# A change to a kernel

A Trainium2 kernel in raw Bass. Each change is traced through the code before it is run; then its result is given, and at the end why.

## The inputs

From the reference program:

~~~python
D_MODEL = 1024
BATCH = 1
SEQ = 256
DEPTH = 2
CHUNK = 64
Q_BLOCK = 128
N_A_LAYERS = DEPTH // 2
N_B_LAYERS = DEPTH - N_A_LAYERS
RWKV_HEAD = 64
RWKV_HEADS = D_MODEL // RWKV_HEAD
DECAY_LORA = 64
ICLR_LORA = 64
GATE_LORA = 160
LNX_EPS = 64e-5
MLA_HEADS = 16
QK_NOPE = 64
QK_ROPE = 32
V_HEAD = 64
Q_LORA = 384
KV_LORA = 256
ROPE_THETA = 10000.0
NEG_INF = -1e30
D_FF = 2816
CONV_W = 3
NORM_EPS = 1e-6
DEPTH_2 = 1
GRID_W = 64
HEAD_DIM = 64
N_Q_HEADS = 8
N_KV_HEADS = 2
Q_PER_KV = N_Q_HEADS // N_KV_HEADS
ATTN_WIDTH = N_Q_HEADS * HEAD_DIM
KV_WIDTH = N_KV_HEADS * HEAD_DIM
AXIAL_DIM = HEAD_DIM // 2
SSD_D_INNER = D_MODEL
SSD_HEADDIM = 64
SSD_HEADS = SSD_D_INNER // SSD_HEADDIM
SSD_GROUPS = 2
SSD_HEADS_PER_GROUP = SSD_HEADS // SSD_GROUPS
SSD_STATE = 128
CONV_K = 5
CHUNK_2 = 128
CONV_CH = SSD_D_INNER + 2 * SSD_GROUPS * SSD_STATE
N_BRANCH = 2
D_FF_2 = ((8 * D_MODEL // 3 + 255) // 256) * 256
EPS = 1e-6
D_IN_PROJ = sum(IN_SPLITS)
def setup_inputs(seed=0):
    out = dict(first_inputs(seed))
    for name, value in second_inputs(seed + 1).items():
        if name != "x":
            out[name + "_2"] = value
    return out
def setup_inputs(seed=0):
    import zlib
    import numpy as np
    out = dict(_drawn_inputs(seed))
    spreads = {}
    factors = {'ffn_conv_b': 5.386,
     'a_w1': 7.915,
     'a_w2': 8.0,
     'q_norm_2': 8.0,
     'k_norm_2': 8.0,
     'conv_b_2': 4.352,
     'd_skip_2': 2.769,
     'norm2_post_2': 2.875,
     'ssd_norm_2': 2.872}
    for name, (base, spread) in spreads.items():
        noise = np.random.default_rng([zlib.crc32(name.encode()), seed]).standard_normal(out[name].shape)
        drawn = base * np.exp(spread * noise) if base else spread * noise
        out[name] = __import__('jax').numpy.asarray(drawn.astype(out[name].dtype))
    for name, factor in factors.items():
        out[name] = (out[name] * factor).astype(out[name].dtype)
    return out
~~~

## The kernel

This version passes the check below. Parts that the changes do not touch are left out, as marked.

~~~python
from contextlib import ExitStack
import numpy as np
import concourse.bass as bass
from concourse import mybir
F32 = mybir.dt.float32
F32R = mybir.dt.float32r
ALU = mybir.AluOpType
ACT = mybir.ActivationFunctionType
AX = mybir.AxisListType.X
P = 128
T = 256
NT = T // P
D = 1024
DC = D // P
HALF = 512
F = 2816
FC = F // P
H = 16
# ... lines 19 to 21 left out
QK = NOPE + ROPE
# ... lines 23 to 33 left out
NEG = -1e30
RING = 4
EARLY = 2
SLOT = 2048
# ... lines 38 to 49 left out
for _name, _n, _dmas in PLAN:
    FIRST[_name] = len(LANDED)
    for _ in range(_n):
# ... lines 53 to 55 left out
        SLOT_WIDTH.append(WIDTH.get(_name, SLOT))
# ... lines 57 to 68 left out
for _q, _tile in enumerate(ROW_TILES):
# ... lines 70 to 74 left out
def constants():
    s, t = np.arange(P)[:, None], np.arange(P)[None, :]
    tok = np.arange(T, dtype=np.float32)
    inv = (1.0 / (10000.0 ** (np.arange(0, ROPE, 2, dtype=np.float32) / ROPE))).astype(np.float32)
    ang = tok[:, None] * inv[None, :]
    c, sn = np.cos(ang), np.sin(ang)
    perm = np.zeros((P, P))
    cosT, sinT = np.zeros((P, T)), np.zeros((P, T))
    half = ROPE // 2
    for lo in range(0, P, ROPE):
        for i in range(half):
            perm[lo + half + i, lo + i] = 1
            perm[lo + i, lo + half + i] = 1
            cosT[lo + i] = cosT[lo + half + i] = c[:, i]
            sinT[lo + i], sinT[lo + half + i] = -sn[:, i], sn[:, i]
    kmask, qmask = np.zeros((P, T)), np.zeros((P, T))
# ... lines 91 to 96 stand in the diff
    axial = lambda a: a.reshape(NT, P, 32).transpose(1, 0, 2).reshape(P, -1)
    return {
        "ident": s == t, "after": s > t, "upto": s <= t, "before": s < t, "from": s >= t,
        "ones": np.ones((P, P)),
        "head_of": s // N == np.arange(2)[None, :], "perm": perm, "cosT": cosT, "sinT": sinT,
# ... lines 102 to 107 stand in the diff
for _k, _v in CONSTANTS.items():
    CONST_AT[_k] = _at
    _at += _v.shape[1]
CONST_W = _at
CONST_SB = CONST_AT["kmask"]
def build(nc, A, const_dram, out):
    with ExitStack() as ctx:
        def sb(name, shape, dtype=F32, stack=ctx):
            return stack.enter_context(nc.sbuf_tensor(name, shape, dtype))
        def sem(name):
            return ctx.enter_context(nc.semaphore(name))
        with ExitStack() as first:
            ring = sb("ring", [P, RING, SLOT], F32, first)
            arena = [sb(f"arena{i}", [P, n, SLOT], F32, first) for i, n in ARENA]
        ring12 = sb("ring12", [P, RING, SLOT], F32R)
        arena12 = [sb(f"arena12_{i}", [P, n, SLOT], F32R) for i, n in ARENA]
        x_sb = sb("x_sb", [P, NT, D])
        cst = sb("cst", [P, CONST_SB])
        cols = sb("cols", [P, 4 * P])
        gpost, gpre = sb("gpost", [P, D]), sb("gpre", [P, D])
        unread = sb("unread", [P, 2, HALF], mybir.dt.bfloat16)
        stat = sb("stat", [P, 704])
        bank = [ctx.enter_context(nc.psum_tensor(f"bank{i}", [P, HALF], F32)) for i in range(8)]
        stat_used = [0]
# ... lines 132 to 135 left out
        def const(name, lo=0, hi=None):
            w = CONSTANTS[name].shape[1]
            return cst[:, CONST_AT[name] + lo:CONST_AT[name] + (w if hi is None else hi)]
        def col(name, i):
            return cols[:, COL[name] + i:COL[name] + i + 1]
        def bufs(i, n, mem=arena):
            tensor = [m for m, (first, count) in zip(mem, ARENA) if first <= i < first + count][0]
            at = [i - first for first, count in ARENA if first <= i < first + count][0]
            return tensor[:, at:at + n, :].rearrange("p b s -> p (b s)")
        def buf(i, lo=0, hi=SLOT, mem=arena):
            return bufs(i, 1, mem)[:, lo:hi]
# ... lines 147 to 152 left out
        def spread(ap, shape):
            return ap.broadcast_to(shape)
        ident = const("ident")
        po_ss, po_var, po_rstd, pr_ss, pr_var, pr_rstd = (small(n) for n in (4, 2, 2, 4, 2, 2))
        minus_half = small(32)
        landed = [sem(f"landed{r}") for r in range(RING)]
        slot_done = sem("slot_done")
        hi_ready, split_ready = sem("hi_ready"), sem("split_ready")
        x_landed = [sem("x_landed0"), sem("x_landed1")]
        const_landed, rows_landed = sem("const_landed"), sem("rows_landed")
        cols_turned, cols_ready, consts_set = sem("cols_turned"), sem("cols_ready"), sem("consts_set")
        side_landed = sem("side_landed")
        gpost_landed, gpre_landed, kv_landed = (sem(n) for n in ("gpost_landed", "gpre_landed", "kv_landed"))
        x_updated, out_stored = sem("x_updated"), sem("out_stored")
        dve_step = sem("dve_step")
        rows_done, post_mul, post_ss, post_var, post_rstd, pre_ss, pre_var, pre_rstd, xn_ready = (
            sem(n) for n in ("rows_done", "post_mul", "post_ss", "post_var", "post_rstd", "pre_ss", "pre_var", "pre_rstd",
                             "xn_ready"))
        squared, var_ready, rstd_ready = (sem(n) for n in ("squared", "var_ready", "rstd_ready"))
        turned, turn_a, turn_v = sem("turned"), sem("turn_a"), sem("turn_v")
        conv_step, act_done, ffn_prod, ffn_hi, ffn_done = (
            sem(n) for n in ("conv_step", "ffn_act_done", "ffn_prod", "ffn_hi", "ffn_done"))
# ... lines 175 to 179 left out
        EARLY_HI = {FIRST[name] + s: i for name, at in HI_OF.items() for s, i in enumerate(at)}
# ... lines 181 to 206 left out
        def wide2(pe, first, nslots, act2, base, before=None, told=None, between=None, second=None):
# ... lines 208 to 228 left out
        def wide_rows(pe, first, order, act2, base, ahead_of, rows=None, told=None):
# ... lines 230 to 252 left out
        def turn_pe(src, base, a, ready=None):
# ... lines 254 to 276 left out
        def split_act(act, n, rounds_on=0):
            r, w = n % RING, SLOT_WIDTH[n]
            act.wait_ge(landed[r], LANDED[n] + rounds_on * 32)
            nc.scalar.activation(buf(hi_of(n), 0, w, arena12), ring[:, r, 0:w], ACT.Copy).then_inc(hi_ready, 1)
        def split_lo(eng, on, n, rounds_on=0):
            r, w = n % RING, SLOT_WIDTH[n]
            eng.wait_ge(hi_ready, SPLIT_NO[n] + 1 + rounds_on * RING)
            on.tensor_tensor(ring12[:, r, 0:w], ring[:, r, 0:w], buf(hi_of(n), 0, w, arena12).bitcast(F32),
                             ALU.subtract).then_inc(split_ready, 1)
# ... lines 286 to 311 left out
        def turn_dve(dve, turn, a, base, hi, lo=None, parts=(0, 1)):
            for q in parts:
                src = bank[base + 2 * a + q][:, :].rearrange("p (c t) -> p c t", t=P)
                at = (slice(None), slice(4 * q, 4 * q + 4), slice(a * P, (a + 1) * P))
                dve.wait_ge(turn_a, half_turns(turn, a) * 2 + q + 1)
                nc.vector.tensor_tensor(chan(lo, arena12)[at], src, chan(hi, arena12)[at].bitcast(F32),
                                        ALU.subtract).then_inc(turn_v, 1)
# ... lines 319 to 395 left out
        def x_scaled(dve, i, a, dst=XN):
# ... lines 397 to 419 left out
        def gained_lo(dve, name, s, hi, raw, lo, chunks=range(4)):
# ... lines 421 to 426 left out
        def downs_hi(act):
            act.wait_ge(nd_landed, DOWN_LANDED)
            act.wait_ge(ffn_done, FC)
            for i, (name, s) in enumerate(DOWN_SIDE):
                gained_hi(act, name, s, buf(DOWN_HI[i], mem=arena12), buf(DOWN_RAW[i])).then_inc(xs_hi, 1)
        def downs_lo(dve):
            for i, (name, s) in enumerate(DOWN_SIDE):
                dve.wait_ge(xs_hi, DOWN_SPLIT0 + i + 1)
                gained_lo(dve, name, s, buf(DOWN_HI[i], mem=arena12), buf(DOWN_RAW[i]), buf(DOWN_RAW[i], mem=arena12)).then_inc(xs_split, 1)
        def latent_front_act(act):
# ... lines 437 to 443 left out
            gained_hi(act, "q_down", 1, buf(hi_of(n), mem=arena12), ring[:, n % RING, :]).then_inc(hi_ready, 1)
# ... lines 445 to 555 left out
        def early_hi(act, f, p):
            act.wait_ge((side_landed, nd_landed)[p], EARLY_LANDED[f][p])
            nc.scalar.activation(buf(EARLY_HI_AT[f][p], mem=arena12), buf(EARLY_RAW[f][p]), ACT.Copy).then_inc(xs_hi, 1)
        def early_lo(dve, f, p):
            dve.wait_ge(xs_hi, EARLY_SPLIT0[f] + p + 1)
            raw = EARLY_RAW[f][p]
            nc.vector.tensor_tensor(buf(raw, mem=arena12), buf(raw), buf(EARLY_HI_AT[f][p], mem=arena12).bitcast(F32),
                                    ALU.subtract).then_inc(xs_split, 1)
        def ffn_pe(pe, f, i, turn):
            first = FIRST[f"ffn_in{f}"]
# ... lines 566 to 591 left out
            def tile(it, j):
                r = (first + j) % RING
                pe.wait_ge(split_ready, SPLIT_NO[first + j] + 1 + it * RING)
# ... lines 595 to 605 left out
            def rows(k, a, halves=(0, 1)):
# ... lines 607 to 633 left out
        def ffn_act(act, f):
            first = FIRST[f"ffn_in{f}"]
            def tile(it, j):
# ... lines 637 to 640 left out
                else:
                    act.wait_ge(slot_done, first + it * RING + (j + 1))
# ... lines 643 to 652 left out
        def ffn_dve(dve, f):
            first = FIRST[f"ffn_in{f}"]
# ... lines 655 to 659 left out
            def tile(it, j):
                gate, up = bank[seat(j)][:, 0:T], bank[seat(j)][:, T:2 * T]
                conv = conv_acc[seat(j)]
                if f < 2:
                    dve.wait_ge(slot_done, first + it * RING + (j + 1))
# ... lines 665 to 706 left out
        ROWS, ROWS_LATE = 15, 11
        rows = [buf(ROWS, 0, P)] + [buf(ROWS_LATE, D + q * P, D + (q + 1) * P) for q in range(3)]
# ... lines 709 to 1123 left out
        def rwkv_act(act):
# ... lines 1125 to 1197 left out
            for l in range(PAIR_BANKS):
# ... lines 1199 to 1201 left out
                a, first = l // 8, bank_heads(l)[0]
                src = bank[4 + l % 4][:, :].rearrange("p (h x t) -> p h x t", x=2, t=P)
# ... lines 1204 to 1230 left out
            for l in range(PAIR_BANKS):
                a, first = l // 8, bank_heads(l)[0]
# ... lines 1233 to 1235 left out
                src = bank[4 + l % 4][:, :].rearrange("p (h x t) -> p h x t", x=2, t=P)
# ... lines 1237 to 1251 left out
            for g in range(6):
                act.wait_ge(u_mm, before_sweep(SWEEPS + 1) + g + 1)
                if g < 2:
                    dst, src = u0[:, g * HALF:(g + 1) * HALF], bank[g][:, :]
                else:
                    dst = sides(W_U1)[:, :, 4 * (g - 2):4 * (g - 1), :]
                    src = bank[g][:, :].rearrange("p (h x n) -> p x h n", x=2, n=N)
# ... lines 1259 to 1287 left out
        def rwkv_dve(dve):
# ... lines 1289 to 1363 left out
            for l in range(PAIR_BANKS):
                a, first = l // 8, bank_heads(l)[0]
                src = bank[4 + l % 4][:, :].rearrange("p (h x t) -> p h x t", x=2, t=P)
# ... lines 1367 to 1386 left out
                nc.vector.tensor_tensor(m, m, spread(const("upto").unsqueeze(1), [P, H, P]), ALU.mult)
            for l in range(PAIR_BANKS):
                a, first = l // 8, bank_heads(l)[0]
                src = bank[4 + l % 4][:, :].rearrange("p (h x t) -> p h x t", x=2, t=P)
# ... lines 1391 to 1430 left out
                nc.vector.tensor_tensor(heads(W_RK[a]), heads(W_RK[a]), spread(const("upto").unsqueeze(1), [P, H, P]),
                                        ALU.mult).then_inc(rk_masked, 1)
# ... lines 1433 to 1500 left out
        def rwkv_pool(pool):
# ... lines 1502 to 1520 left out
            pool.dma_start(buf(W_LNX, 0, D), A["a_lnx_w"][0].partition_broadcast(P)).then_inc(lnx_landed, 16)
            pool.dma_start(buf(W_LNX, D, 2 * D), A["a_lnx_b"][0].partition_broadcast(P)).then_inc(lnx_landed, 16)
            pool.wait_ge(y_saved, 16)
            pool.wait_ge(solved, 2)
            nc.gpsimd.memset(buf(W_U0, D, 2 * D), 0.0).then_inc(s1_zeroed, 1)
# ... lines 1526 to 1570 left out
        QM = QK + NT
# ... lines 1572 to 1576 left out
        (lat_ready, lat_turned, lat_hi, lat_in, krope_in, nope_evac, vh_evac, q_evac, perm_mm, kv_mm, q_odd, q_roped, s_mm, sm_max,
         sm_exp, p_ready, pt_mm, pt_evac, pv_mm, q_cos) = (
            sem(n) for n in ("lat_ready", "lat_turned", "lat_hi", "lat_in", "krope_in", "nope_evac", "vh_evac",
# ... lines 1580 to 1595 left out
        def mla_pe(pe):
# ... lines 1597 to 1682 left out
            def swapped(s):
# ... lines 1684 to 1688 left out
                nc.tensor.matmul(bank[PERM_BANK[s]][:, T:2 * T], const("perm"), q_raw[s % 2], start=True, stop=True).then_inc(perm_mm, 1)
            v = toks(M_V)
            def scores(h):
                if h == 0:
# ... lines 1693 to 1695 left out
                    pe.wait_ge(kv_landed, 32)
# ... lines 1697 to 1781 left out
        def mla_act(act):
# ... lines 1783 to 1799 left out
            def kv_weights_hi(s):
# ... lines 1801 to 1805 left out
                nc.scalar.activation(buf(KV_W_HI[s], mem=arena12), buf(KV_W[s]), ACT.Copy).then_inc(xs_hi, 1)
# ... lines 1807 to 1890 left out
        def mla_dve(dve):
# ... lines 1892 to 1900 left out
            def latents_lo(a, n):
                for c in LAT_C[n]:
                    dve.wait_ge(lat_hi, 5 * a + LAT_C[n][-1] + 1)
                    nc.vector.scalar_tensor_tensor(lat[1][lat_cells(c, a)], lat_bank(c, a), lat_gain(c),
                                                   lat[0][lat_cells(c, a)].bitcast(F32), ALU.mult, ALU.subtract).then_inc(lat_in, 1)
# ... lines 1906 to 1915 left out
            def kv_weights_lo(s):
                kv_half_lo(s, 0, SLOT).then_inc(xs_split, 1)
# ... lines 1918 to 1930 left out
            kv_half_lo(0, SLOT // 2, SLOT).then_inc(xs_split, 1)
# ... lines 1932 to 1974 left out
            def normalized(q):
# ... lines 1976 to 1980 left out
                for a in range(NT):
                    nc.vector.tensor_tensor(toks(M_O)[:, a, q * HALF:(q + 1) * HALF].rearrange("p (h n) -> p h n", n=N),
                                            bank[O_BANK[q][a]][:, :].rearrange("p (h n) -> p h n", n=N),
                                            spread(inverse[:, :, a:a + 1], [P, 8, N]), ALU.mult).then_inc(o_ready, 1)
            def o_lo(q):
                for a in range(NT):
                    dve.wait_ge(o_in, 4 + 2 * q + a + 1)
                    at = (slice(None), slice(4 * q, 4 * q + 4), slice(a * P, (a + 1) * P))
                    nc.vector.tensor_tensor(chan(M_OT_LO, arena12)[at],
                                            bank[(4, 0)[q] + a][:, :].rearrange("p (c t) -> p c t", t=P),
                                            chan(M_OT, arena12)[at].bitcast(F32), ALU.subtract).then_inc(o_split, 1)
# ... lines 1992 to 2027 left out
        def mla_pool(pool):
            for i, at in enumerate((slice(0, 2), slice(2, 3), slice(3, 4))):
# ... lines 2030 to 2032 left out
            for dst, name in ((kT, "kmask"), (qT, "qmask")):
# ... lines 2034 to 2036 left out
                src = const_dram[QK:QM, CONST_AT[name]:CONST_AT[name] + T]
                pool.dma_start(dst[QK:QM, :, :], src.unsqueeze(1).broadcast_to([NT, H, T])).then_inc(kv_landed, 16)
            for s in range(4):
# ... lines 2040 to 2042 left out
                nc.gpsimd.tensor_tensor(q_cosed[s % 2], q_raw[s % 2], const("cosT"), ALU.mult).then_inc(q_cos, 1)
        B_H, B_XC, B_XS, B_Z, B_GA, B_GS, B_QK, B_QR, B_QT, B_P, B_OT = 0, 1, 3, 4, 5, 6, 7, 8, 9, 10, 12
        B_H_LO, B_OT_LO, B_SQ_LO, B_T2_LO = 11, 9, 1, 9
        B_XF, B_XB, B_LHS, B_CARRY, B_GP, B_E, B_Y, B_SQ = 1, 2, 7, 8, 17, 11, 0, 2
# ... lines 2047 to 2051 left out
        qr = buf(B_QR, 0, NT * HD).rearrange("p (a n) -> p a n", a=NT)
        rot_tmp = [buf(B_QR, NT * HD + i * HD // 2, NT * HD + (i + 1) * HD // 2) for i in range(2)]
        qgT = buf(B_QT, 0, GJ * T).rearrange("p (j t) -> p j t", t=T)
        kgT = buf(B_QT, GJ * T, (GJ + 1) * T)
# ... lines 2056 to 2066 stand in the diff
        d_skip = arena_small[:, 512:512 + H]
        q_gain, k_gain = (arena_small[:, 768 + i * N:768 + (i + 1) * N] for i in range(2))
        qk_ss, qk_var, qk_rstd = (arena_small[:, 540 + 20 * i:560 + 20 * i] for i in range(3))
        g_max, g_nmax, g_sum, g_inv = (arena_small[:, 600 + 16 * i:616 + 16 * i] for i in range(4))
        carry_decay = arena_small[:, 700:700 + 4 * H]
        carry_x = [buf(B_CARRY, d * D, (d + 1) * D) for d in range(2)]
        yg_gain = buf(B_P, 0, D)
        yg_ss, yg_var, yg_rstd = (arena_small[:, 670 + 2 * i:672 + 2 * i] for i in range(3))
        (kv_evac, dt_read, conv2_done, xc_done, qg_evac, z_evac, gate_evac, dt_neg, dt_exp, dt_ln, a_exp,
         adt_ready, qk_roped, qk_turned, qk_in, cb_mm, cb_in, xs_turned, xs_in, xd_f_ready, xd_b_ready) = (
# ... lines 2077 to 2085 stand in the diff
        def q_weights_hi(act):
            act.wait_ge(nd_landed, Q_LANDED)
            act.wait_ge(ffn_done, 2 * FC)
            for s in range(2):
                nc.scalar.activation(buf(Q_HI[s], mem=arena12), buf(Q_RAW[s]), ACT.Copy).then_inc(xs_hi, 1)
        def q_weights_lo(dve):
            for s in range(2):
                dve.wait_ge(xs_hi, Q_SPLIT0 + s + 1)
                nc.vector.tensor_tensor(buf(Q_RAW[s], mem=arena12), buf(Q_RAW[s]), buf(Q_HI[s], mem=arena12).bitcast(F32),
                                        ALU.subtract).then_inc(xs_split, 1)
        def block_pe(pe):
# ... lines 2097 to 2099 left out
            def query(a, chunks):
                for k in chunks:
# ... lines 2102 to 2104 left out
                    w = [buf(at[s], mem=arena12)[:, kk * HALF:(kk + 1) * HALF] for at in (Q_HI, Q_RAW)]
# ... lines 2106 to 2154 left out
            wide2(pe, FIRST["z"], 4, h2, 0, told=first_rows, between=tokens_turned, second=6)
            pe.wait_ge(qk_roped, NT)
# ... lines 2157 to 2163 left out
            pe.wait_ge(adt_ready, 1)
            keep_busy(pe, 4, 3, 3 * P)
            for i, (mask, cells) in enumerate((("after", adt[:, 0, 0:H]), ("upto", adt[:, 1, 0:H]),
# ... lines 2167 to 2172 stand in the diff
                    pe.wait_ge(sm_exp, H + i - 1)
                for a in range(NT):
                    mm = nc.tensor.matmul(bank[g][:, a * T:(a + 1) * T], qgT[g * N:(g + 1) * N, j, a * P:(a + 1) * P],
# ... lines 2176 to 2184 left out
                                                 gp_buf[i % 3][:, a * T + b * P:a * T + (b + 1) * P], ident)
                mm.then_inc(pt_mm, 1)
            def values(i):
# ... lines 2188 to 2194 stand in the diff
                    mm = nc.tensor.matmul(bank[3][g * N:(g + 1) * N, (j % 2) * T:(j % 2 + 1) * T],
                                          vg[:, b, g * N:(g + 1) * N], gpt_buf[i % 2][:, b * T:(b + 1) * T],
# ... lines 2197 to 2202 stand in the diff
                    turn_p(k - 1)
                if k >= 2:
                    values(k - 2)
# ... lines 2206 to 2212 left out
            wide2(pe, FIRST["gates"], 4, h2, 4, before=first_gate, between=attention_step)
            wide2(pe, FIRST["gates"] + 4, 4, h2, 4, between=second_gate)
            attention_step(GH)
# ... lines 2216 to 2230 stand in the diff
            xf, xb = toks(B_XF), toks(B_XB)
            def mix_tokens(h):
                pe.wait_ge(m_ready, h + 1)
                hv = slice(h * N, (h + 1) * N)
                for a in range(NT):
                    for i, xd in enumerate((xf, xb)):
                        mm = by_columns(bank[4 + 2 * a + h // 8][:, (h % 8) * N:(h % 8 + 1) * N],
                                        e_buf[h % E_BUFS][:, (2 * i + a) * P:(2 * i + a + 1) * P], xd[:, a, hv], i == 0, i == 1)
                mm.then_inc(ssd_mm, 1)
            def carry(d):
                pe.wait_ge(carried, d + 1)
                if d == 0:
                    pe.wait_ge(o_split, 8 + 2)
                else:
                    pe.wait_ge(off_scaled, 2)
                for g in range(2):
                    nc.tensor.matmul(bank[2 + g][:, :], cb[g][:, 4 + d, :], carry_x[d][:, g * HALF:(g + 1) * HALF],
                                     start=True, stop=True).then_inc(off_mm, 1)
# ... lines 2249 to 2260 left out
            pe.wait_ge(e_ready, H)
            pe.wait_ge(off_scaled, 4)
            def y_turn(a):
                pe.wait_ge(yn_ready, a + 1)
# ... lines 2265 to 2285 left out
            pe.wait_ge(off_scaled, 4)
            wide_rows(pe, FIRST["attn_proj"], ((0, 0), (0, 1), (1, 0), (1, 1)), chan2(B_OT, B_OT_LO), 0, attention_rows,
                  told=attn_rows)
            wide_rows(pe, FIRST["ssd_proj"], PAIRS_ORDER, chan2(B_SQ, B_SQ_LO), 4, ssd_rows, told=first_rows)
            wide_rows(pe, FIRST["w_out"], HALVES_ORDER, chan2(B_T2, B_T2_LO), 4, out_rows, rows=4)
        def block_act(act):
# ... lines 2292 to 2323 left out
            act.wait_ge(first_rows, 1)
# ... lines 2325 to 2328 left out
            act.wait_ge(carry_mm, 1)
            nc.scalar.activation(carry_decay, bank[3][:, 0:4 * H], ACT.Exp).then_inc(carry_ready, 1)
            def exps(i):
                act.wait_ge(sm_max, H + i + 1)
                if i >= 3:
                    act.wait_ge(pt_mm, H + i - 2)
                for a in range(NT):
                    op = nc.scalar.activation(gp_buf[i % 3][:, a * T:(a + 1) * T], bank[i % GKV][:, a * T:(a + 1) * T], ACT.Exp,
# ... lines 2337 to 2342 stand in the diff
                    act.wait_ge(pv_mm, H + i - 1)
                nc.scalar.activation(gpt_buf[i % 2], bank[2][:, :], ACT.Copy).then_inc(pt_evac, 1)
            def first_gate():
# ... lines 2346 to 2351 left out
            def outputs(b):
                act.wait_ge(pv_mm, H + 4 * (b + 1))
                nc.scalar.activation(buf(B_OT, b * HALF, (b + 1) * HALF, arena12), bank[3][:, :], ACT.Copy).then_inc(o_in, 1)
            for k in range(GH):
# ... lines 2356 to 2361 stand in the diff
                    outputs(0)
                ahead(act, FIRST["gates"] + k + 2, split_act)
            evac(GH - 1)
            for h in range(H):
# ... lines 2366 to 2369 left out
                act.wait_ge(seg_mm, h + 1)
                if h >= E_BUFS:
                    act.wait_ge(ssd_mm, h - E_BUFS + 1)
                nc.scalar.activation(e_buf[h % E_BUFS], bank[h % 2][:, :], ACT.Exp).then_inc(e_ready, 1)
            second_gate()
            for a in range(NT):
                act.wait_ge(yz_ready, a + 1)
# ... lines 2377 to 2389 left out
        def block_dve(dve):
# ... lines 2391 to 2402 left out
            for a in range(NT):
                op = nc.vector.scalar_tensor_tensor(adt[:, a, :], a_log[:, 0, :], -1.0, dt[:, a, :], ALU.mult, ALU.mult)
# ... lines 2405 to 2409 left out
            for c in range(XC):
# ... lines 2411 to 2416 left out
                for j in (0, 1, 3, 4):
                    shift = j - 2
                    dst = slice(max(0, -shift), T - max(0, shift))
                    src = slice(max(0, shift), T - max(0, -shift))
# ... lines 2421 to 2428 left out
            for g in range(2):
# ... lines 2430 to 2434 left out
                nc.vector.tensor_copy(cb[g][:, 4:6, :], blocks[:, 1:3, :]).then_inc(cb_in, 1)
# ... lines 2436 to 2438 left out
            for gain, lo, n in ((q_gain, 0, GH), (k_gain, GH, GKV)):
                cells = qk[:, :, lo * N:(lo + n) * N].rearrange("p a (h n) -> p a h n", n=N)
                op = nc.vector.tensor_tensor(cells, cells, spread(gain.unsqueeze(1).unsqueeze(1), [P, NT, n, N]), ALU.mult)
            link(dve, op)
            for a in range(NT):
                src = qk[:, a, :].rearrange("p (h r n) -> p h r n", r=2, n=32)
                dst = qr[:, a, :].rearrange("p (h r n) -> p h r n", r=2, n=32)
                t0, t1 = (x.rearrange("p (h r n) -> p h r n", r=2, n=16) for x in rot_tmp)
                cos, sin = (spread(const(n, a * 32, (a + 1) * 32).rearrange("p (r n) -> p r n", r=2).unsqueeze(1),
                                   [P, nh, 2, 16]) for n in ("acos", "asin"))
                x1, x2 = src[:, :, :, 0:16], src[:, :, :, 16:32]
                for lo, f1, f2, op in ((0, cos, sin, ALU.subtract), (16, sin, cos, ALU.add)):
# ... lines 2451 to 2455 left out
                last.then_inc(qk_roped, 1)
                dve.wait_ge(qk_roped, a + 1)
# ... lines 2458 to 2461 left out
            nc.vector.tensor_copy(buf(B_QT, 0, HALF), bank[0][:, :]).then_inc(qk_in, 1)
            nc.vector.tensor_copy(buf(B_QT, HALF, 2 * HALF), bank[1][:, :]).then_inc(qk_in, 1)
# ... lines 2464 to 2478 left out
            def outputs(b):
                dve.wait_ge(o_in, 8 + b + 1)
                at = slice(b * HALF, (b + 1) * HALF)
                nc.vector.tensor_tensor(buf(B_OT_LO, mem=arena12)[:, at], bank[3][:, :], buf(B_OT, mem=arena12)[:, at].bitcast(F32),
                                        ALU.subtract).then_inc(o_split, 1)
            by_head = lambda ap: ap.rearrange("p a (h n) -> p a h n", n=N)
            xs, xf, xb = (by_head(toks(m)) for m in (B_XS, B_XF, B_XB))
            def sources(k):
                if k == 1:
                    dve.wait_ge(xs_in, 4)
                    nc.vector.tensor_tensor(xf, xs, spread(dt[:, :, 0:H].unsqueeze(3), [P, NT, H, N]), ALU.mult).then_inc(xd_f_ready, 1)
                elif k == 2:
                    dve.wait_ge(cb_in, 2)
                    nc.vector.tensor_tensor(xb, xs, spread(dt[:, :, H:2 * H].unsqueeze(3), [P, NT, H, N]), ALU.mult).then_inc(xd_b_ready, 1)
                elif k == 3:
                    dve.wait_ge(xd_b_ready, 1)
                    nc.vector.tensor_tensor(xs, xs, spread(d_skip.unsqueeze(1).unsqueeze(3), [P, NT, H, N]), ALU.mult).then_inc(dx_ready, 1)
                elif k == 4:
                    dve.wait_ge(carry_ready, 1)
                    for d, xd in enumerate((xf[:, 0], xb[:, 1])):
# ... lines 2499 to 2511 stand in the diff
                if k == 5:
# ... lines 2513 to 2524 stand in the diff
                nc.vector.tensor_tensor(carry_x[d][:, g * HALF:(g + 1) * HALF].rearrange("p (h n) -> p h n", n=N),
                                        bank[2 + g][:, :].rearrange("p (h n) -> p h n", n=N),
                                        spread(decay.unsqueeze(2), [P, 8, N]), ALU.mult).then_inc(off_scaled, 1)
            def carried_on(d, g):
                dve.wait_ge(off_scaled, 2 * d + g + 1)
# ... lines 2530 to 2532 left out
                if g == 1:
                    op.then_inc(dx_ready, 1)
            def second_gate():
                after_slots(dve, "gates", 8)
                for j in range(4):
# ... lines 2538 to 2545 stand in the diff
                if h in (4, 5):
                    off_diagonal(0, h - 4)
                if h in (6, 7):
# ... lines 2549 to 2556 left out
            dve.wait_ge(ssd_mm, H)
            dve.wait_ge(dx_ready, 1 + NT)
# ... lines 2559 to 2570 left out
            def mixed(a):
                if a == 0:
                    dve.wait_ge(gate_evac, 9)
                    dve.wait_ge(first_rows, 2)
# ... lines 2575 to 2581 left out
            for a in range(NT):
# ... lines 2583 to 2586 left out
                nc.vector.tensor_tensor(y[:, a, :], y[:, a, :], toks(B_Z)[:, a, :], ALU.mult).then_inc(yz_ready, 1)
# ... lines 2588 to 2590 left out
            dve.wait_ge(yg_gain_landed, 16)
            for a in range(NT):
                dve.wait_ge(rstd_ready, 10 + a + 1)
                nc.vector.scalar_tensor_tensor(y[:, a, :], y[:, a, :], yg_rstd[:, a:a + 1], yg_gain, ALU.mult,
                                               ALU.mult).then_inc(yn_ready, 1)
# ... lines 2596 to 2609 left out
        def block_params_sp(sp):
# ... lines 2611 to 2613 left out
            for dst, names in ((dt_bias, ("dt_bias_f_2", "dt_bias_b_2")), (a_log, ("a_log_f_2", "a_log_b_2"))):
                for i, name in enumerate(names):
                    sp.dma_start(dst[:, 0, i * H:(i + 1) * H], A[name][0].partition_broadcast(P)).then_inc(side_landed, 16)
            sp.dma_start(d_skip, A["d_skip_2"][0].partition_broadcast(P)).then_inc(side_landed, 16)
        def block_pool(pool):
            pool.wait_ge(adt_ready, 1)
            pool.wait_ge(split_ready, SPLIT_NO[FIRST["xbc"] + 1] + 1)
            for n in range(FIRST["xbc"] + 2, FIRST["z"] + 2):
                split_lo(pool, nc.gpsimd, n)
# ... lines 2623 to 2635 stand in the diff
        def weights_sp(sp):
            def into(n, width=SLOT):
                if n >= RING:
                    sp.wait_ge(slot_done, n - RING + 1)
                return ring[:, n % RING, 0:width]
            def send(n, dst, src):
                sp.dma_start(dst, src).then_inc(landed[n % RING], 16)
            def rows_of(name, w, chunks, slots=None):
                count = {k: c for k, c, _ in PLAN}[name]
                for s in slots or range(count):
                    n = FIRST[name] + s
                    dst = into(n, chunks * w.shape[1]).rearrange("p (k n) -> p k n", k=chunks)
                    send(n, dst, w[s * chunks * P:(s + 1) * chunks * P, :].rearrange("(k p) n -> p k n", p=P))
            def columns_of(name, w, width, slots=None):
                chunks = w.shape[0] // P
# ... lines 2651 to 2654 left out
            def early_in(f, p, w_in):
                src = w_in.rearrange("(k p) (g n) -> p k g n", p=P, g=2)
                dst = buf(EARLY_RAW[f][p]).rearrange("p (k g n) -> p k g n", k=DC, g=2)
                for g in range(2):
                    sp.dma_start(dst[:, :, g, :], src[:, :, g, p * P:(p + 1) * P]).then_inc((side_landed, nd_landed)[p], 16)
            def ffn(f, w_in, w_out):
                src = w_in.rearrange("(k p) (g n) -> p k g n", p=P, g=2)
                first = FIRST[f"ffn_in{f}"]
                def tile(it, j):
                    r = (first + j) % RING
                    sp.wait_ge(slot_done, it * RING + (first + j - RING + 1))
# ... lines 2666 to 2668 left out
                    for g in range(2):
                        sp.dma_start(dst[:, :, g, :], src[:, :, g, at]).then_inc(landed[r], 16)
# ... lines 2671 to 2673 left out
                for s in range(FC // 2):
                    if f == 0 and s in (4, 7):
                        sp.wait_ge(ffn_done, FC)
                        for i in ((0, 1) if s == 4 else (2,)):
                            name, q = DOWN_SIDE[i]
                            src = A["kv_w_down"] if name == "kv_down" else A["q_w_down"][0]
                            sp.dma_start(buf(DOWN_RAW[i], 0, 4 * DOWN_W[name]).rearrange("p (k n) -> p k n", k=4),
                                         src[q * HALF:(q + 1) * HALF, :].rearrange("(k p) n -> p k n", p=P)).then_inc(nd_landed, 16)
# ... lines 2682 to 2725 left out
            for s in range(2):
                dst = buf(KV_W[s]).rearrange("p (k x h n) -> p k x h n", k=2, x=2, n=N)
                src = A["kv_w_up"][:, s * D:(s + 1) * D].rearrange("(k p) (h x n) -> p k x h n", p=P, x=2, n=N)
                for k in range(2):
                    for x in range(2):
                        sp.dma_start(dst[:, k, x], src[:, k, x]).then_inc(KV_IN[s][0], 16)
            for s in range(4):
                n = FIRST["q_up"] + s
                dst = into(n, 3 * 4 * QK).rearrange("p (k n) -> p k n", k=3)
                src = A["q_w_up"][0][:, s * 4 * QK:(s + 1) * 4 * QK].rearrange("(k p) (h n) -> p k h n", p=P, n=QK)
# ... lines 2736 to 2768 left out
            sp.wait_ge(seg_mm, H)
# ... lines 2770 to 2772 left out
            sp.wait_ge(yn_ready, NT)
# ... lines 2774 to 2885 left out
def kernel(**inputs):
# ... lines 2887 to 2895 left out
    const_dram = nc.dram_tensor("constants", (P, CONST_W), F32, kind="ExternalInput").ap()
# ... lines 2897 to 2900 left out
~~~

## The check

Each version is built for the chip and then run in the instruction-level simulator with its race detector on. The run must end, and the outputs must be finite and agree with the reference within bounds. A version can fail by a data race, a semaphore race, a deadlock, NaN or inf, wrong values, a read of memory that it has not written, or a refusal by the build. The simulator fills memory that was never written with NaN and refuses most reads of bytes that still belong to an earlier tile.

## Change 1, to the kernel above

~~~diff
--- before.py
+++ after.py
@@ -91,6 +91,11 @@
     for i in range(NT):
         kmask[QK + i, (2 * i + 1) * N:(2 * i + 2) * N] = 1
         qmask[QK + i, 2 * i * N:(2 * i + 1) * N] = NEG
+    head = np.arange(H)
+    seg_side, seg_rows = np.zeros((P, H, P)), np.zeros((P, 4, P))
+    for lo in (0, 32):
+        seg_side[lo + head, head] = 1
+        seg_rows[64 + lo + np.arange(4), np.arange(4)] = -1
     ktok = lambda a: a.reshape(NT, P, half).transpose(1, 0, 2).reshape(P, -1)
     inv2 = (10000.0 ** (-np.arange(0, 32, 2, dtype=np.float32) / 32)).astype(np.float32)
     a2 = np.stack([(tok // 64)[:, None] * inv2, (tok % 64)[:, None] * inv2], 1)
@@ -102,6 +107,7 @@
         "kcos": ktok(c), "ksin": ktok(sn),
         "acos": axial(np.cos(a2)), "asin": axial(np.sin(a2)),
         "kmask": kmask, "qmask": qmask,
+        "seg_side": seg_side.reshape(P, -1), "seg_rows": seg_rows.reshape(P, -1),
     }
 CONSTANTS = {k: np.asarray(v, np.float32) for k, v in constants().items()}
 CONST_AT, _at = {}, 0
@@ -2056,11 +2062,14 @@
         gp_buf = [buf(B_P, 0, HALF), buf(B_P, HALF, 2 * HALF), buf(B_GP, 0, HALF)]
         gpt_buf = [buf(B_P, (2 + i) * HALF, (3 + i) * HALF) for i in range(2)]
         cb = [buf(B_GP, HALF + g * 768, HALF + (g + 1) * 768).rearrange("p (n l) -> p n l", l=P) for g in range(2)]
-        seg_lhs = [buf(B_LHS, i * HALF, (i + 1) * HALF).rearrange("p (n l) -> p n l", l=P) for i in range(2)]
+        SEG_K, SEG_ROWS = 100, (B_LHS, 3 * HALF, SLOT)
+        SEG_SIDES = ((B_LHS, 0, 10), (B_QT, 10, 6))
+        side_cells = lambda at, first, n: (at, first * P, (first + n) * P)
+        seg_rows, seg_sides = buf(*SEG_ROWS, arena12), [buf(*side_cells(*side), arena12) for side in SEG_SIDES]
+        seg_dram = nc.dram_tensor("seg_rows_turned", (2, H, 4, P), F32R, kind="Internal").ap()
+        seg_saved, seg_landed, SEG_LANDED0 = lnx_landed, kv_landed, 32
         E_BUFS = 4
         e_buf = [buf(B_E, i * HALF, (i + 1) * HALF) for i in range(E_BUFS)]
-        odd_lhs_ready = s1_zeroed
-        seg_masks = cst[:, CONST_AT["after"]:CONST_AT["after"] + 4 * P].rearrange("p (m t) -> p m t", t=P)[:, 0:4:2, :]
         arena_small = buf(B_OT, GJ * T, SLOT)
         (dt_bias, a_log, dt_x, dt_n, dt_e, dt_l, dt, adt) = (
             arena_small[:, i * 64:(i + 1) * 64].rearrange("p (a h) -> p a h", a=NT) for i in range(8))
@@ -2077,9 +2086,9 @@
             sem(n) for n in ("kv_evac", "dt_read", "conv2_done", "xc_done", "qg_evac", "z_evac",
                              "gate_evac", "dt_neg", "dt_exp", "dt_ln", "a_exp", "adt_ready", "qk_roped", "qk_turned",
                              "qk_in", "cb_mm", "cb_in", "xs_turned", "xs_in", "xd_f_ready", "xd_b_ready"))
-        (carry_mm, carry_ready, carried, off_mm, off_scaled, lhs_ready, seg_mm, e_ready, m_ready, ssd_mm, dx_ready, yz_ready, yn_ready, yg_gain_landed, first_rows,
+        (carry_mm, carry_ready, carried, off_mm, off_scaled, rows_split, seg_mm, e_ready, m_ready, ssd_mm, dx_ready, yz_ready, yn_ready, yg_gain_landed, first_rows,
          attn_gated, mix_ready) = (
-            sem(n) for n in ("carry_mm", "carry_ready", "carried", "off_mm", "off_scaled", "lhs_ready", "seg_mm", "e_ready", "m_ready", "ssd_mm", "dx_ready", "yz_ready", "yn_ready",
+            sem(n) for n in ("carry_mm", "carry_ready", "carried", "off_mm", "off_scaled", "rows_split", "seg_mm", "e_ready", "m_ready", "ssd_mm", "dx_ready", "yz_ready", "yn_ready",
                              "yg_gain_landed", "first_rows", "attn_gated", "mix_ready"))
         attn_rows = cb_mm
         B_MIX, B_T2, B_DX, B_GATED = 11, 10, 3, 3
@@ -2167,6 +2176,13 @@
                                                ("before", adt[:, 1, H:2 * H]), ("from", adt[:, 0, H:2 * H]))):
                 mm = nc.tensor.matmul(bank[3][:, i * H:(i + 1) * H], const(mask), cells, start=True, stop=True)
             mm.then_inc(carry_mm, 1)
+            def cumulated():
+                pe.wait_ge(carry_ready, 1)
+                for d, mask in enumerate(("upto", "from")):
+                    for a in range(NT):
+                        mm = nc.tensor.matmul(bank[3][0:H, (2 * d + a) * P:(2 * d + a + 1) * P], adt[:, a, d * H:(d + 1) * H],
+                                              const(mask), start=True, stop=True)
+                mm.then_inc(carry_mm, 1)
             def scores(i):
                 j, g = i // GKV, i % GKV
                 if i >= 2:
@@ -2188,7 +2204,7 @@
                 j, g = i // GKV, i % GKV
                 pe.wait_ge(pt_evac, H + i + 1)
                 if i == 0:
-                    pe.wait_ge(carry_ready, 1)
+                    pe.wait_ge(rows_split, 1)
                 if i == 4:
                     pe.wait_ge(o_split, 8 + 1)
                 for b in range(NT):
@@ -2197,6 +2213,8 @@
                                           start=(b == 0), stop=(b == NT - 1))
                 mm.then_inc(pv_mm, 1)
             def attention_step(k):
+                if k == 1:
+                    cumulated()
                 if k < GH:
                     scores(k)
                 if 1 <= k <= GH:
@@ -2216,15 +2234,12 @@
             def segments(h):
                 if h < 2:
                     pe.wait_ge(sm_exp, H + GH - 1 + h)
-                if h >= 2 and h % 2 == 1:
-                    pe.wait_ge(odd_lhs_ready, 1 + h // 2)
-                else:
-                    pe.wait_ge(lhs_ready, h + 1 if h < 2 else 2 + h // 2)
+                if h == 0:
+                    pe.wait_ge(seg_landed, SEG_LANDED0 + 16 * 7)
                 if h >= 2:
                     pe.wait_ge(e_ready, h - 1)
-                for n, right in enumerate(("upto", "upto", "from", "from")):
-                    mm = nc.tensor.matmul(bank[h % 2][:, n * P:(n + 1) * P], seg_lhs[h % 2][:, n, :], const(right), start=True, stop=True)
-                mm.then_inc(seg_mm, 1)
+                nc.tensor.matmul(bank[h % 2][:, :], seg_sides[h // 10][0:SEG_K, h % 10 * P:(h % 10 + 1) * P], seg_rows[0:SEG_K, :],
+                                 start=True, stop=True).then_inc(seg_mm, 1)
             segments(0)
             segments(1)
             attention_step(GH + 1)
@@ -2337,6 +2352,10 @@
                                               bias=g_nmax[:, 2 * i + a:2 * i + a + 1], scale=GQA_SCALE,
                                               accum_out=g_sum[:, 2 * i + a:2 * i + a + 1])
                 op.then_inc(sm_exp, 1)
+            def rows_hi():
+                act.wait_ge(carry_mm, 2)
+                act.wait_ge(seg_landed, SEG_LANDED0 + 16 * 3)
+                nc.scalar.activation(seg_rows[0:H, :], bank[3][0:H, :], ACT.Copy).then_inc(carry_ready, 1)
             def evac(i):
                 act.wait_ge(pt_mm, H + i + 1)
                 if i >= 2:
@@ -2356,6 +2375,8 @@
                 if k == 4:
                     first_gate()
                 exps(k)
+                if k == 1:
+                    rows_hi()
                 if k >= 1:
                     evac(k - 1)
                 if k == 5:
@@ -2499,13 +2520,10 @@
                         nc.vector.tensor_tensor(carry_x[d].rearrange("p (h n) -> p h n", n=N), xd,
                                                 spread(carry_decay[:, 2 * d * H:(2 * d + 1) * H].unsqueeze(2), [P, H, N]),
                                                 ALU.mult).then_inc(carried, 1)
-            def left_sides(h):
-                if h >= 2:
-                    dve.wait_ge(seg_mm, h - 1)
-                cells = adt.rearrange("p a (d h) -> p d a h", d=2)[:, :, :, h:h + 1]
-                nc.vector.tensor_tensor(seg_lhs[h % 2].rearrange("p (d a) l -> p d a l", d=2),
-                                        spread(seg_masks.unsqueeze(2), [P, 2, NT, P]), spread(cells, [P, 2, NT, P]),
-                                        ALU.mult).then_inc(lhs_ready, 1)
+            def rows_lo():
+                dve.wait_ge(carry_ready, 2)
+                nc.vector.tensor_tensor(seg_rows[32:32 + H, :], bank[3][0:H, :], seg_rows[0:H, :].bitcast(F32),
+                                        ALU.subtract).then_inc(rows_split, 1)
             for k in range(GH):
                 maxima(k)
                 normalize(k)
@@ -2513,12 +2531,13 @@
                     outputs(0)
                 ahead(dve, FIRST["gates"] + k + 2, split_dve)
                 sources(k)
-                if k in (5, 6):
-                    left_sides(k - 5)
+                if k == 1:
+                    rows_lo()
             def matrices(h):
                 dve.wait_ge(e_ready, h + 1)
-                nc.vector.tensor_tensor(e_buf[h % E_BUFS], e_buf[h % E_BUFS], cb[h // 8][:, 0:4, :].rearrange("p n l -> p (n l)"),
-                                        ALU.mult).then_inc(m_ready, 1)
+                nc.vector.scalar_tensor_tensor(e_buf[h % E_BUFS], e_buf[h % E_BUFS], 1.0,
+                                               cb[h // 8][:, 0:4, :].rearrange("p n l -> p (n l)"), ALU.min,
+                                               ALU.mult).then_inc(m_ready, 1)
             def off_diagonal(d, g):
                 dve.wait_ge(off_mm, 2 * d + g + 1)
                 decay = carry_decay[:, (2 * d + 1) * H + 8 * g:(2 * d + 1) * H + 8 * (g + 1)]
@@ -2538,8 +2557,6 @@
                     nc.vector.tensor_copy(buf(B_GS, j * HALF, (j + 1) * HALF), bank[4 + j][:, :]).then_inc(gate_evac, 1)
             second_gate()
             for h in range(H):
-                if h + 2 < H and h % 2 == 0:
-                    left_sides(h + 2)
                 matrices(h)
                 if h == 2:
                     outputs(1)
@@ -2623,13 +2640,22 @@
                 if n == FIRST["xbc"] + 3:
                     pool.wait_ge(var_ready, 9 + 1)
                     nc.gpsimd.tensor_tensor(qk_rstd, qk_var, minus_half[:, 0:NT * (GH + GKV)], ALU.pow).then_inc(rstd_ready, 1)
+            pool.wait_ge(qk_roped, NT)
+            for at, first, n in SEG_SIDES:
+                cells = slice(CONST_AT["seg_side"] + first * P, CONST_AT["seg_side"] + (first + n) * P)
+                pool.dma_start(buf(*side_cells(at, first, n), arena12), const_dram[:, cells].bitcast(F32R)).then_inc(seg_landed, 16)
+            pool.dma_start(seg_rows, const_dram[:, CONST_AT["seg_rows"]:CONST_AT["seg_rows"] + HALF].bitcast(F32R)).then_inc(seg_landed, 16)
+            pool.wait_ge(rows_split, 1)
+            rows = seg_rows.rearrange("p (n t) -> p n t", t=P)
+            for x in range(2):
+                pool.dma_start(seg_dram[x], rows[32 * x:32 * x + H]).then_inc(seg_saved, 16)
+            pool.wait_ge(seg_saved, SEG_LANDED0 + 32)
+            for x in range(2):
+                for at, first, n in SEG_SIDES:
+                    cells = buf(*side_cells(at, first, n), arena12)[64 + 32 * x:64 + 32 * x + 4].rearrange("n (h t) -> n h t", t=P)
+                    pool.dma_start(cells, seg_dram[x, first:first + n].rearrange("h n t -> n h t")).then_inc(seg_landed, 16)
             pool.wait_ge(pv_mm, H + GH)
             pool.dma_start(yg_gain, A["ssd_norm_2"][0].partition_broadcast(P)).then_inc(yg_gain_landed, 16)
-            for h in range(3, H, 2):
-                pool.wait_ge(seg_mm, h - 1)
-                cells = adt.rearrange("p a (d h) -> p d a h", d=2)[:, :, :, h:h + 1]
-                nc.gpsimd.tensor_tensor(seg_lhs[1].rearrange("p (d a) l -> p d a l", d=2), spread(seg_masks.unsqueeze(2), [P, 2, NT, P]),
-                                        spread(cells, [P, 2, NT, P]), ALU.mult).then_inc(odd_lhs_ready, 1)
             for a in range(NT):
                 pool.wait_ge(var_ready, 10 + a + 1)
                 nc.gpsimd.tensor_tensor(yg_rstd[:, a:a + 1], yg_var[:, a:a + 1], minus_half[:, 0:1], ALU.pow).then_inc(rstd_ready, 1)
~~~

### Trace

1. The hunks in order.
- Constants: adds `seg_side` [128, 2048] and `seg_rows` [128, 512] at the end of the table.
- Views: `seg_lhs`, `seg_masks` and `odd_lhs_ready` go. `seg_rows` sits in slot 7 cells 1536..2047, sides in slot 7 0..1279 and slot 9 1280..2047. DRAM tensor `seg_dram` is added; `lnx_landed` and `kv_landed` are reused.
- Semaphores: `lhs_ready` becomes `rows_split`.
- PE: `cumulated` on bank 3; `values(0)` waits `rows_split`; `segments` becomes one matmul with K=100.
- ACT: `rows_hi` at k == 1.
- DVE: `rows_lo` at k == 1; `matrices` gains a min with 1.0; `left_sides` goes.
- Pool: seven DMAs in a chain; the odd left sides go.

2. Algebra. Side rows 0..15 and 32..47 are one-hot in the head, repeated over l. Their product with `seg_rows` gives hi[h,n,t] + lo[h,n,t]. Rows 64..67 and 96..99 of `seg_rows` hold -1 at `64 + lo + n`, and the sides there receive hi and lo of [n, h, l]. The result is cum(t) - cum(l). The old form summed s > l and s <= t with "after" and "upto". For t >= l the two are equal; backward, "from" gives the sum over t <= s < l, equal to the old one. Row 16..31, 48..63 and 68..95 are zero from the constants, so K=100 reads no garbage.

3. The wrong triangle. There the old sum was 0 and exp gave 1. Now the exponent is positive. `ALU.min` with 1.0 restores 1 before the product with `cb`. Can Exp overflow? If |cum| passes about 88 within 128 tokens, E holds inf, and min(inf, 1) is 1, so no inf leaves `matrices`. The draw of `a_log_f_2` and `dt_bias_f_2` is left out, so the size is not known. An inf on the way remains a possibility, not a finding.

4. Where the buffers lie. The tuple gives B_QK=7, B_QR=8, B_QT=9, B_P=10, B_OT=12; the second gives B_LHS=7, B_CARRY=8. So `carry_x` is in slot 8 and does not meet the sides in slot 9. In slot 9, `qgT` takes 0..1023 (GJ=4, T=256), `kgT` 1024..1279, and the side starts at 10*128 = 1280 and ends at 2048. `outputs(b)` writes `B_OT_LO`=9 at 0..1023 only. `B_T2_LO`=9 is for the final projection, after `ssd_mm`, which follows every segment.

5. Slot 7. The q and k cells are NT*(GH+GKV)*N = 2*10*64 = 1280, exactly the first side. Is `qk` still read when Pool writes? Pool first does `pool.wait_ge(qk_roped, NT)`; `last.then_inc(qk_roped, 1)` is on VectorE, whose queue the Trainium skill's TensorE page calls strict FIFO, and after it `qr`, not `qk`, is used. The layout line of `vg` is left out; the gap 1280..1535 is just NT*128 wide, which fits it.

6. Hi and lo. `cumulated` waits `carry_ready` 1, so ACT's read of bank 3 for `carry_decay` is finished. Four matmuls write [0:16] at columns 0, 128, 256, 384, each alone with start=True, so cleared written-bits harm nothing. The last increments `carry_mm` to 2. `rows_hi` waits 2 and `SEG_LANDED0 + 16 * 3` = 80, copies to partitions 0..15, increments `carry_ready` to 2. `rows_lo` waits 2 and writes partitions 32..47. Its inputs are one PSUM and one SBUF tensor, both from partition 0, so the VectorE limits on two PSUM inputs or two SBUF quadrants are not touched. `values(0)` waits `rows_split` 1 before it overwrites bank 3. ACT, DVE and PE take the bank in turn.

7. Semaphore counts. `kv_landed` has two mask DMAs in `mla_pool`: 32. The three constant DMAs bring 80, the four turned ones 144 = 32 + 112, which is what `segments(0)` waits for. Could 80 be met by wrong increments? The last four are issued after `rows_split`, which needs `rows_hi` past its wait, so no. `lnx_landed` has two in `rwkv_pool`: 32; two saves bring 64, the waited value. Older waits at 32 belong to earlier phases. `carry_ready` is waited at 1 by `sources(4)`, later than both increments, harmless.

8. DMA chain. Save x=0 reads rows 0..15, x=1 rows 32..47, shapes [16, 4, 128] on both ends. Loads go to partitions 64..67 and 96..99, with [4, 10, 128] and [4, 6, 128] from "h n t -> n h t". Loads wait for `seg_saved`, thus no DRAM race; the constant DMAs to those partitions had landed, since `rows_split` follows the wait at 80. The Trainium skill's DMA page says a float32r destination always casts and that casts need GpSimd; every one of these is on `pool`. The PE operands are F32R on both sides; 0, 1 and -1 are exact and the saved values were written as F32R by ACT and DVE.

9. Deadlock, run by hand. PE step 1: `cumulated`, `scores(1)`, `turn_p(0)`. ACT k=1: `exps(1)` needs scores(1) and DVE `maxima(1)`, then `rows_hi`, then `evac(0)` and `ahead`. DVE k=1: `maxima`, `normalize`, `ahead` for gates+3, `sources(1)`, `rows_lo`. Slot gates+3 needs only the slot four earlier, the last of z, already consumed. PE step 2 meets `values(0)` waiting `rows_split`. Nothing in that chain needs PE past step 1. Pool holds at `rows_split` and then `pv_mm`; its printed z splits stand ahead of that. `segments(0)` needs only the Pool chain, which does not depend on later PE work. No cycle appears.

10. Segments at the ends. h=0 uses `seg_sides[0]` 0..127; h=9 1152..1279; h=10 `seg_sides[1]` 0..127; h=15 640..767 of 768. One matmul writes 512 fp32, one bank. From h=2 it waits `e_ready` h-1, which frees bank h%2. With `left_sides` gone, its waits on `seg_mm` protected only `seg_lhs`. The later `sp.wait_ge(seg_mm, H)` still counts 16.

11. Precision. hi plus lo on both sides keeps the difference close to fp32, and at t = l the terms cancel in pairs.

12. Weighing. The riskiest new access is Pool's write over slot 7 and slot 9, closed by `pool.wait_ge(qk_roped, NT)` and by the side's start at cell 1280. What stays open is a large Exp in the wrong triangle, bounded by the min, and left-out tenants of slot 7 above 1536. The forecast is that the version passes.

Verdict before the run: it passes the check (chance of passing: 69 in 100).

### Result

The version produced NaN or inf.

~~~text
NonfiniteError: dt.float32@bank1_set:[[512, 128], [1, 512]]_acted has 2974 nonfinite elements, 4.5379638671875%
~~~

## Trying a fix

Step 3 left this open: the 2974 nonfinite elements named in `bank1_set` and `_acted` are Exp results on `bank[1]`, overflowing at positive exponents. `ALU.min` in `matrices` acts afterwards. The exponents need a cap at 0 between the segment matmul and Exp.

~~~diff
--- before.py
+++ after.py
@@ -2389,5 +2389,5 @@
                 if h in (4, 12):
                     ahead(act, FIRST["ssd_proj"] + h // 12, split_act)
-                act.wait_ge(seg_mm, h + 1)
+                act.wait_ge(rows_split, h + 2)
                 if h >= E_BUFS:
                     act.wait_ge(ssd_mm, h - E_BUFS + 1)
@@ -2534,4 +2534,9 @@
                 if k == 1:
                     rows_lo()
+            def cap_exponents(h):
+                dve.wait_ge(seg_mm, h + 1)
+                cells = bank[h % 2][:, :].rearrange("p (n t) -> p n t", t=P)
+                nc.vector.scalar_tensor_tensor(cells, cells, 0.0, spread(const("ones").unsqueeze(1), [P, 4, P]), ALU.min,
+                                               ALU.mult).then_inc(rows_split, 1)
             def matrices(h):
                 dve.wait_ge(e_ready, h + 1)
@@ -2557,6 +2562,9 @@
                     nc.vector.tensor_copy(buf(B_GS, j * HALF, (j + 1) * HALF), bank[4 + j][:, :]).then_inc(gate_evac, 1)
             second_gate()
+            cap_exponents(0)
             for h in range(H):
                 matrices(h)
+                if h + 1 < H:
+                    cap_exponents(h + 1)
                 if h == 2:
                     outputs(1)
~~~

Every exponent reaching Exp is at most 0, so it cannot overflow. `rows_split` stands at 1 after `rows_lo`, hence `h + 2`; each further increment follows the ACT wait through `e_ready`. PE rewrites the bank only after Exp. The new risk is a deadlock: VectorE now waits for segment h+1 before its later work of step h, and the PE and ACT loop lines are partly left out. The order likely fits. Chance of passing: 80 in 100.

The patched version passed the check.

The run confirms that capping the segment exponents at 0 clears the overflow, and that the VectorE waits, guessed against left-out PE and ACT loop lines, do not deadlock in the simulator; the patched version was not run on a chip. It cures the fault. It gives up the VectorE relief: `left_sides` took nine VectorE passes of 512 cells per partition (heads 0 and 1 and the even heads from 2 to 14), and the cap takes sixteen of that size, one per head between segment and Exp. The single matmul per head and the removal of the seven odd left sides from Pool remain. `ALU.min` with 1.0 is now redundant.

## Why change 1 failed

The check lists "NaN or inf" as a failure, and the run shows that this covers an intermediate result. Before the change the masked product put 0 in the wrong triangle, so exp gave 1 there.

On a chip, min(inf, 1.0) is 1 by arithmetic and the min is the printed consumer, so likely only the checker objects; not run.

The trace in hindsight. Step 3 reached the mechanism: "If |cum| passes about 88 within 128 tokens, E holds inf". It then set this aside because "no inf leaves `matrices`", and step 12 called it "bounded by the min". The assumption was that only a value that spreads counts, although the check's own list does not limit "NaN or inf" to the outputs.

The printed order `ACT.Exp).then_inc(e_ready, 1)`, then `dve.wait_ge(e_ready, h + 1)`, shows the inf standing in `e_buf` before any clamp. The draws of `a_log` and `dt_bias` are left out, so the exact size could not be fixed, but this should have ranked as the leading fault.

Step 5 also leaned on a guess, that the unprinted `vg` layout "fits" 1280..1535; the patched version keeps that placement and passes. The counts 80 and 144 in step 7 are right. Two slips did no harm: step 1 speaks of seven DMAs on Pool, but the hunk issues nine (three constants, two saves, four loads), of which seven increment `seg_landed`; and step 9 says that `segments(0)` needs only the Pool chain, but it also keeps its printed wait on `sm_exp`.

To carry over. When a masked sum before an exp is replaced by a difference of running sums, check the sign and size of the exponent in the cells that the mask used to zero; a clamp after the exp comes too late for a check that rejects inf on the way.
